# A change to a kernel

A Trainium2 kernel in Tile. Each change is traced through the code before it is run; then its result is given, and at the end why.

## The reference

~~~python
import numpy as np
def setup_inputs():
    batch, n_heads, seq_t, seq_s, channels = 8, 12, 512, 512, 64
    return {
        "x": np.random.randn(batch, n_heads, seq_t, channels).astype(np.float32),
        "y": np.random.randn(batch, n_heads, seq_s, channels).astype(np.float32),
    }
def reference(x: np.ndarray, y: np.ndarray) -> np.ndarray:
    return np.einsum('bhtc,bhsc->bhts', x, y).astype(np.float32)
import numpy as _np_drawn
_drawn = setup_inputs
def setup_inputs():
    _np_drawn.random.seed(105514959)
    return _drawn()
~~~

## The kernel

This version passes the check below.

~~~python
from contextlib import ExitStack
import concourse.bass as bass
import concourse.tile as tile
from concourse import bass_utils, mybir
from concourse._compat import with_exitstack
@with_exitstack
def kernel_body(
    ctx: ExitStack,
    tc: tile.TileContext,
    x: bass.AP,
    y: bass.AP,
    out: bass.AP,
):
    nc = tc.nc
    B, H, T, C = x.shape
    _, _, S, _ = y.shape
    P = 128
    G = 16
    Q = P // G
    R = T // Q
    NG = B * H // G
    NH = 2 * NG
    V = G // 4
    K = 8
    E = R // K
    D = 32
    SLOTS = 5
    TURNS = NH // 2
    SPLIT = V * NH - 2 * V + 1
    GROUP = 4
    MANY = 2
    BANKS = MANY * K + 2
    BEHIND = {SPLIT: range(3), SPLIT + 4: range(3, 5)}
    APART = ((32, 4, 0), (33, 4, 8), (52, 11, 16), (53, 11, 38))
    REST = 60
    TURN = 4 * V
    LANES = TURN // 2
    fp32 = mybir.dt.float32
    bf16 = mybir.dt.bfloat16
    u32 = mybir.dt.uint32
    COPY = mybir.ActivationFunctionType.Copy
    assert C == 2 * D and S == T and R == 2 * D and Q * V == D
    xv = x.rearrange("b h t c -> (b h t c)").rearrange("(g p n) -> g p n", p=P, n=R * C)
    yv = y.rearrange("b h t c -> (b h t c)").rearrange("(g p n) -> g p n", p=P, n=R * C)
    ov = out.rearrange("b h t s -> (b h t s)").rearrange(
        "(o u h q n) -> o h q u n", u=2, h=V, q=Q * E, n=K * S
    )
    wide = out.rearrange("b h t s -> (b h t s)").rearrange(
        "(o u g q n) -> o g q u n", u=2, g=V // 2, q=Q * E, n=2 * K * S
    )
    WIDE = [o for o in range(2 * V, V * NH) if o % (2 * V) >= 2 * V - 2]
    sb = ctx.enter_context(tc.tile_pool(name="sb", bufs=1))
    ps = ctx.enter_context(tc.tile_pool(name="ps", bufs=1, space=bass.MemoryType.PSUM))
    slot_row = sb.tile([P, SLOTS * K * S], fp32, name="slots")
    slots = [slot_row[:, i * K * S:(i + 1) * K * S] for i in range(SLOTS)]
    keep = sb.tile([P, (NG - 1) * R * D + (2 * NG - 1) * R // 2 * D], u32, name="keep")
    xks = [
        keep[:, i * R * D:(i + 1) * R * D].bitcast(bf16).rearrange("p (r c) -> p r c", c=C)
        for i in range(NG - 1)
    ]
    y_places = [
        keep[:, (2 * (NG - 1) + i) * R // 2 * D:(2 * (NG - 1) + i + 1) * R // 2 * D]
        for i in range(2 * NG - 1)
    ]
    ybs = [y_places[:NG - 1], y_places[NG - 1:]]
    x_wide = ybs[1][0].rearrange("p (k h w q) -> p k h w q", k=K, h=2, w=2)
    spare = sb.tile([P, 2, D], fp32, name="spare")
    xbs = [sb.tile([P, K * E * D], u32, name=f"xb{half}") for half in range(2)]
    xTs = [sb.tile([P, K * D * E], u32, name=f"xT{i}") for i in range(2)]
    yTs = [sb.tile([P, D * R // 2], u32, name=f"yT{i}") for i in range(2)]
    pms = [ps.tile([P, 4, S], fp32, name=f"pm{i}") for i in range(2)]
    engines = {"act": nc.scalar, "dve": nc.vector, "pool": nc.gpsimd, "pe": nc.tensor, "sp": nc.sync}
    sems, ticks, known, snaps, writer, readers = {}, {}, {e: {} for e in engines}, {}, {}, {}
    def need(name, points, known_by=None, held=None):
        best = {}
        for p, v in points:
            if known[name].get(p, 0) < v:
                best[p] = max(best.get(p, 0), v)
        for p, v in list(best.items()):
            if any(snaps[q, w].get(p, 0) >= v for q, w in best.items() if q != p):
                del best[p]
        if known_by is not None:
            assert all(p in dict(known_by) and v <= dict(known_by)[p] for p, v in best.items())
        for p, v in best.items():
            if held is not None:
                held.append((p, v))
            elif known_by is None:
                engines[name].wait_ge(sems[p], v)
            known[name][p] = v
            for q, w in snaps[p, v].items():
                known[name][q] = max(known[name].get(q, 0), w)
    lanes = {"act": ("act", *(f"ev{i}" for i in range(LANES))), "dve": ("dve", "tr")}
    def emit(name, make, reads=(), writes=(), dma=None, lane=None, known_by=None, held=None):
        points = [writer[r] for r in (*reads, *writes) if r in writer]
        points += [v for w in writes for v in readers.get(w, ())]
        if name == "pool" and name in ticks:
            points.append((name, ticks[name]))
        need(name, points, known_by, held)
        p, step = (lane or name, 1) if dma is None else (f"dma{dma}", 16)
        if p not in sems:
            sems[p] = tc.alloc_semaphore(p)
        if held is not None:
            held.append(make)
        elif make is not None:
            make().then_inc(sems[p], step)
        at = (p, ticks.get(p, 0) + step)
        ticks[p] = at[1]
        snaps[at] = {**known[name], p: at[1]}
        if dma is None:
            for q in lanes.get(name, (name,)):
                snaps[at][q] = ticks.get(q, 0)
        for r in reads:
            readers.setdefault(r, []).append(at)
        for w in writes:
            writer[w], readers[w] = at, []
    made_slots, loaded, held = [], {}, {}
    in_front = ["dve", "pool", "dve", "act"]
    def copy(name, dst, src, reads, writes):
        emit(
            name,
            lambda: nc.scalar.activation(dst, src, COPY)
            if name == "act"
            else engines[name].tensor_copy(dst, src),
            reads,
            writes,
        )
    def both(i):
        return [("slot", i, 0), ("slot", i, 1)]
    def slot():
        made_slots.append((len(made_slots) + 1) % SLOTS)
        return made_slots[-1]
    def load(n):
        i = loaded[n] = slot()
        emit(
            "sp",
            lambda: nc.sync.dma_start(slots[i], (yv if n % 2 else xv)[n // 2]),
            writes=both(i),
            dma=i,
        )
    def compress(n):
        i = loaded.pop(n)
        g = n // 2
        if n % 2 == 0:
            xk = g % (NG - 1)
            dst = xks[xk].rearrange("p r c -> p (r c)")
            copy("act", dst, slots[i], both(i), [("xk", xk)])
            return
        ys = slots[i].rearrange("p (r c) -> p r c", c=C)
        for half in range(2):
            b = g % (NG - 1 + half)
            yv2 = ybs[half][b].bitcast(bf16).rearrange("p (j c w) -> p j w c", j=R // 2, w=2)
            for ch in range(2):
                copy(
                    in_front[2 * half + ch],
                    yv2[ch * 64:(ch + 1) * 64],
                    ys[half * 64:(half + 1) * 64, :, ch * D:(ch + 1) * D].rearrange(
                        "p (j w) c -> p j w c", w=2
                    ),
                    both(i),
                    [("yb", half, b, ch)],
                )
    def mix(i, name, part):
        g, half = divmod(i, 2)
        ch, u = divmod(part, 2)
        lo = half * 64 + u * D
        xk = g % (NG - 1)
        xv2 = xbs[half].bitcast(bf16).rearrange("p (k e c u) -> p k e c u", k=K, e=E, u=2)
        copy(
            name,
            xv2[part * D:(part + 1) * D, :, :, :, u],
            xks[xk][lo:lo + D, :, ch * D:(ch + 1) * D].rearrange("p (e k) c -> p k e c", k=K),
            [("xk", xk)],
            [("xb", half, part)],
        )
    def transposes(i):
        g, half = divmod(i, 2)
        b = g % (NG - 1 + half)
        emit(
            "dve",
            lambda: nc.vector.transpose(
                xTs[half].rearrange("p (k r e) -> p k e r", k=K, e=E),
                xbs[half].rearrange("p (k e c) -> p k e c", k=K, e=E),
            ),
            [("xb", half, part) for part in range(4)],
            [("xT", half)],
        )
        emit(
            "dve",
            lambda: nc.vector.transpose(
                yTs[half].rearrange("p (r j) -> p j r", r=D),
                ybs[half][b].rearrange("p (j c) -> p j c", c=D),
            ),
            [("yb", half, b, ch) for ch in range(2)],
            [("yT", half)],
            lane=None if half and i > 1 else "tr",
        )
        if half and i > 1:
            emit(
                "dve",
                lambda: nc.vector.tensor_copy(
                    x_wide,
                    xTs[1].rearrange("p (k h q w) -> p k h w q", k=K, h=V, w=2)[:, :, V - 2:],
                ),
                [("xT", 1)],
                [("x_wide",)] + [("yb", 1, 0, ch) for ch in range(2)],
                lane="tr",
            )
    def products(o, k):
        i, half, pm = o // V, o // V % 2, k // 4
        emit("pe", None, [("xT", half), ("yT", half)] + [("x_wide",)] * (half and i > 1), [("pm", pm)],
             known_by=[(f"ev{(2 * o + pm - 2) % LANES}", i + 1), ("tr", i + 1)])
    def four(j, pm, wide):
        half, h = divmod(j, V)
        xT = xTs[half].bitcast(bf16).rearrange("p (k h m) -> p k h m", k=K, h=V)
        yT = yTs[half].bitcast(bf16)
        xw = ybs[1][0].bitcast(bf16).rearrange("p (k h w m) -> p k h w m", k=K, h=2, w=2)
        for b in range(4):
            if not wide:
                last = nc.tensor.matmul(
                    pms[pm][:, b, :], xT[:, 4 * pm + b, h, :], yT[:, h * S:(h + 1) * S],
                    start=True, stop=True,
                )
                continue
            for i in range(2):
                at = V - 2 + i
                last = nc.tensor.matmul(
                    pms[pm][i * 64:(i + 1) * 64, b, :], xw[:, 4 * pm + b, i, j % 2, :],
                    yT[:, at * S:(at + 1) * S],
                    start=True, stop=True,
                )
        return last
    def all_products():
        with nc.tensor.Fori(2, 2 * TURNS + 1, 2) as t:
            counts = nc.tensor.snap(t - 1), t
            def tile(j, wide=False):
                count = counts[j // V]
                if j % V == 0:
                    nc.tensor.wait_ge(sems["tr"], count)
                for pm in range(2):
                    nc.tensor.wait_ge(sems[f"ev{(2 * j + pm - 2) % LANES}"], count)
                    four(j, pm, wide).then_inc(sems["pe"], 1)
            for j in range(2 * V - 2):
                tile(j)
                for o in BEHIND:
                    if o % (2 * V) == j:
                        with nc.tensor.If(t == 2 * (o // (2 * V) + 1)):
                            for step in held[o]:
                                if callable(step):
                                    step().then_inc(sems["pe"], 1)
                                else:
                                    nc.tensor.wait_ge(sems[step[0]], step[1])
            for wide, turns in enumerate((t < 4, t > 2)):
                with nc.tensor.If(turns):
                    for j in range(2 * V - 2, 2 * V):
                        tile(j, bool(wide))
    kept = keep[:, :BANKS * S].bitcast(fp32)
    runs = kept[:, :MANY * K * S].rearrange("p (j n) -> p j n", j=MANY)
    picked = keep[:, 3 * NG * R // 2 * D:].bitcast(bf16)[:, :BANKS * 96].rearrange("p (b m) -> p b m", b=BANKS)
    def pick():
        half, h = divmod(SPLIT % (2 * V), V)
        xT = xTs[half].bitcast(bf16).rearrange("p (k h q u) -> p k h q u", k=K, h=V, u=2)[:, :, h, :, 0]
        under = [("yb", 1, b, ch) for b in range(NG - 3, NG - 1) for ch in range(2)]
        for at, (p, many, first) in enumerate(APART):
            emit(
                "dve",
                lambda: nc.vector.tensor_copy(
                    picked[:, :MANY * K, p:p + 4 * many - 3:4].rearrange("p (j k) e -> p j k e", j=MANY),
                    xT[:, :, first:first + MANY * many].rearrange("p k (j e) -> p j k e", j=MANY),
                ),
                [("xT", half)],
                [("picked", at)] + (under if at == 0 else []),
            )
        emit(
            "dve",
            lambda: nc.vector.tensor_copy(
                picked[:, MANY * K:, 32::4].rearrange("p b (r c) -> p b r c", c=4),
                xT[:, :, REST:].rearrange("p (c b) r -> p b r c", b=2),
            ),
            [("xT", half)],
            [("picked", len(APART))],
        )
    def pieces(o):
        half, h = divmod(SPLIT % (2 * V), V)
        yT = yTs[half].bitcast(bf16)
        held[o] = []
        for g in BEHIND[o]:
            pm = (g - BEHIND[o][0]) % 2
            banks = range(g * GROUP, min(BANKS, (g + 1) * GROUP))
            def make(banks=banks, pm=pm):
                for b, bank in enumerate(banks):
                    last = nc.tensor.matmul(
                        pms[pm][:96, b, :], picked[:, bank, :], yT[:, h * S:(h + 1) * S],
                        start=True, stop=True,
                    )
                return last
            emit(
                "pe", make, [("picked", at) for at in range(len(APART) + 1)] + [("yT", half)],
                [("pm", pm)], held=held[o],
            )
            copy(
                "act" if pm else "dve", kept[:96, banks[0] * S:(banks[-1] + 1) * S],
                pms[pm].rearrange("p j s -> p (j s)")[:96, :len(banks) * S],
                [("pm", pm)], [("xk", g)],
            )
        need("pe", [v for pm in range(2) for v in readers[("pm", pm)]], held=held[o])
    def step(at):
        to = spare[0:17:4, :, at * D // 2:(at + 1) * D // 2]
        emit(
            "pool",
            lambda: nc.gpsimd.dma_start(to, xv[0, 0:5].rearrange("p (a b c) -> p a b c", a=2, c=D)[:, :, 0, :D // 2]),
            dma="side",
        )
    def send():
        dst = ov[SPLIT // V, SPLIT % V][:, 0]
        for p, many, first in APART:
            name = "sp" if many == 4 else "pool"
            if first == APART[-1][2]:
                step(1)
            emit(
                name,
                lambda: engines[name].dma_start(
                    dst[first:first + MANY * many].rearrange("(j e) n -> e j n", j=MANY),
                    runs[p:p + 4 * many - 3:4],
                ),
                reads=[("xk", g) for g in range(NG - 1)],
                dma=made_slots[-1] if name == "sp" else "side",
            )
        emit(
            "sp",
            lambda: nc.sync.dma_start(
                dst[REST:].rearrange("r (c n) -> (r c) n", c=4), kept[32:93:4, MANY * K * S:]
            ),
            reads=[("xk", g) for g in range(NG - 1)],
            dma=made_slots[-1],
        )
    def store(o, s):
        i, h = divmod(o, V)
        to, src = ov[i, h], slots[s]
        if o in WIDE:
            second = o % 2
            to = wide[i, V // 2 - 1]
            if 0 < s + 1 - second < SLOTS:
                if second:
                    src = slot_row[:, (s - 1) * K * S:(s + 1) * K * S]
                    emit("sp", lambda: nc.sync.dma_start(to, src), reads=both(s - 1) + both(s), dma=s)
                return
            to = to[:, :, second * K * S:(second + 1) * K * S]
        if o == SPLIT:
            to, src = to[:, 1], src[1::2]
        emit("sp", lambda: nc.sync.dma_start(to, src), reads=both(s), dma=s)
    def result(o, s):
        for k in range(0, K, 4):
            pm = k // 4
            products(o, k)
            emit(
                "act",
                lambda: nc.scalar.activation(
                    slots[s][:, k * S:(k + 4) * S], pms[pm].rearrange("p j s -> p (j s)"), COPY
                ),
                [("pm", pm)],
                [("slot", s, pm)],
                lane=f"ev{(2 * o + pm) % LANES}",
            )
        if o < V * NH - 1:
            store(o, s)
    def prepare(i):
        if i < NH:
            transposes(i)
        if i + 1 < NH:
            for part in range(4):
                mix(i + 1, "dve", part)
    with tc.tile_critical(sync_engine=mybir.EngineType.Pool) as work:
        for at in (LANES - 2, LANES - 1):
            sems[f"ev{at}"] = tc.alloc_semaphore(f"ev{at}")
            ticks[f"ev{at}"] = 1
            nc.scalar.sem_inc(sems[f"ev{at}"], 1)
        for g in range(SLOTS):
            load(g)
        step(0)
        for half, name in enumerate(("dve", "pool")):
            emit(
                name,
                lambda: engines[name].memset(xbs[half], 0.0),
                writes=[("xb", half, part) for part in range(4)],
            )
        front = []
        for n in range(2 * NG):
            if n == 11:
                result(3, slot())
            compress(n)
            mix(n // 4, "pool", n % 4)
            if n == 4:
                transposes(0)
            if n < 5:
                load(n + SLOTS)
            elif n in (6, 8):
                load(n // 2 + 7)
            elif n < 10:
                front.append(slot())
            if n > 7 and n < 11:
                result(n - 8, front[n - 8])
            if n == 9:
                transposes(1)
        prepare(2)
        for o in range(V, V * NH):
            result(o, slot())
            if o in BEHIND:
                pieces(o)
            if o == max(BEHIND):
                send()
            if o % V == V - 1:
                prepare(o // V + 2)
            if o == SPLIT - V - 1:
                pick()
        all_products()
    with tc.tile_critical() as rest:
        need("dve", [(p, ticks[p]) for p in ("dmaside", *(f"dma{i}" for i in range(SLOTS)))])
    tc.add_manual_dep(
        rest, work.name,
        mybir.DependencyInfo(mybir.DependencyClass.NoSync, mybir.DependencyReason.DATA),
        reason="the transfers are awaited behind the work",
    )
    last = nc.sync.dma_start(wide[NH - 1, V // 2 - 1][:, :, K * S:], slots[made_slots[-1]])
    tc.add_manual_dep(
        last.ins, rest.name,
        mybir.DependencyInfo(mybir.DependencyClass.NoSync, mybir.DependencyReason.DATA),
        reason="the other transfers are awaited while the last store runs",
    )
_INS = ['x', 'y']
_OUTS = [((8, 12, 512, 512), 'float32')]
def kernel(**inputs):
    import numpy as _np
    import concourse.bacc as _bacc
    import concourse.tile as _tile
    from concourse import mybir as _mybir
    from concourse.bass_utils import run_bass_kernel_spmd as _run
    nc = _bacc.Bacc("TRN2", target_bir_lowering=False, num_devices=1)
    arrays, args = {}, []
    for name in _INS:
        a = _np.ascontiguousarray(inputs[name])
        if a.dtype.kind in "iu":
            a = a.astype(_np.int64)
        arrays[f"in_{name}_dram"] = a
        args.append(nc.dram_tensor(f"in_{name}_dram", a.shape, _mybir.dt.from_np(a.dtype), kind="ExternalInput").ap())
    for i, (shape, dtype) in enumerate(_OUTS):
        dt = _mybir.dt.from_np(_np.dtype(dtype))
        args.append(nc.dram_tensor(f"out_{i}_dram", shape, dt, kind="ExternalOutput").ap())
    with _tile.TileContext(nc) as tc:
        kernel_body(tc, *args)
    r = _run(nc, [arrays], core_ids=[0])
    got = tuple(r.results[0][f"out_{i}_dram"] for i in range(len(_OUTS)))
    return got[0]
~~~

## The check

Each version is built for the chip and then run in the instruction-level simulator with its race detector on. The run must end, and the outputs must be finite and agree with the reference within bounds. A version can fail by a data race, a semaphore race, a deadlock, NaN or inf, wrong values, a read of memory that it has not written, or a refusal by the build. The simulator fills memory that was never written with NaN and refuses most reads of bytes that still belong to an earlier tile. Tile gives a tile its slot at its first write; tiles of one tag take their slots in the order in which the code first writes them, while other ready work may be reordered; a deadlock over slots is found when the kernel is built.

## Change 1, to the kernel above

~~~diff
--- before.py
+++ after.py
@@ -249,7 +249,7 @@
                                     step().then_inc(sems["pe"], 1)
                                 else:
                                     nc.tensor.wait_ge(sems[step[0]], step[1])
-            for wide, turns in enumerate((t < 4, t > 2)):
+            for wide, turns in enumerate((t % 10 == 2, t % 10 > 2)):
                 with nc.tensor.If(turns):
                     for j in range(2 * V - 2, 2 * V):
                         tile(j, bool(wide))
~~~

### Trace

1. The diff has one hunk, in `all_products`. The pair `(t < 4, t > 2)` that picks the form of the last two tiles of a turn becomes `(t % 10 == 2, t % 10 > 2)`. It governs, inside `tile(j, bool(wide))` for j = 6 and 7, the matmuls into `pms[0]` and `pms[1]`, the waits on the `ev` lanes and the increments of `pe`. No buffer, shape or other semaphore is altered.

2. Constants. B·H = 96 and G = 16 give NG = 6, NH = 12, V = 4, TURNS = 6, LANES = 8, SPLIT = 48 − 8 + 1 = 41. `nc.tensor.Fori(2, 2 * TURNS + 1, 2)` runs t = 2, 4, 6, 8, 10, 12. Turn t covers the eight results o = 4(t − 2) to 4(t − 2) + 7.

3. Old conditions: t = 2 takes the narrow form, and t = 4 to 12 take the wide one; each turn takes exactly one. New conditions, with t % 10 = 2, 4, 6, 8, 0, 2:
 - t = 2: first true, second false, narrow, as before.
 - t = 4, 6, 8: first false, second true, wide, as before.
 - t = 10: remainder 0; `0 == 2` is false and `0 > 2` is false, so neither body runs.
 - t = 12: remainder 2, narrow instead of wide.

4. Is the remainder of a loop register a legal expression on the tensor queue? The code already forms `t - 1` and compares `t` with constants, and expressions are lowered to register operations. Whether the remainder is among them is not shown by the printed lines. The values in step 3 hold if it is accepted; a small chance of a refusal stays open.

5. First turns, t = 2 to 8. Each tile runs `four(j, pm, wide).then_inc(sems["pe"], 1)` for two pm, so a turn adds 16. After four turns `pe` = 64, the same as before the change. Nothing differs through there, so no new access or order arises.

6. Turn t = 10, o = 32 to 39. The loop `for j in range(2 * V - 2)` runs j = 0 to 5 and adds 12, so `pe` = 76. The held steps cannot add to it: `BEHIND` has keys 41 and 45, and their `If` asks for t == 2·(41 // 8 + 1) = 12 and 2·(45 // 8 + 1) = 12. Tiles j = 6 and 7, results 38 and 39, are skipped with their four increments.

7. What does the scalar queue expect? `products(o, k)` calls `emit("pe", None, ...)`, which counts one tick without an instruction, two per result. The tick for o = 38, pm = 0 is 2·38 + 1 = 77. No held pieces were counted before it, since `pieces(41)` comes later. The activation in `result(38, ...)` reads `("pm", 0)`, whose writer is (pe, 77), so `need` emits a wait for `pe` ≥ 77. The scalar queue had known only up to 76 from result 37, so the wait is not dropped.

8. Could the tensor queue supply tick 77 from the next turn? At t = 12, counts are (11, 12). Tile j = 0 first waits `tr` ≥ 11. `tr` rises once per i, and its eleventh tick comes from `transposes(10)`, issued after result 35, whose products are done; this wait can be met.

9. The next line, `wait_ge(sems[f"ev{(2 * j + pm - 2) % LANES}"], count)` with j = 0, pm = 0, is `ev6` ≥ 11. Lane 6 is incremented by results with 2o % 8 = 6, that is o = 3, 7, ..., 35, 39, 43, 47, plus the initial `sem_inc`. After result 35 it is 1 + 9 = 10. The eleventh is the activation of o = 39, pm = 0.

10. That activation stands behind result 38 on the scalar queue, which waits for `pe` ≥ 77. The Trainium skill states in its PSUM page that the ScalarE queue is strict FIFO, so 39 cannot overtake 38. The tensor queue holds at `ev6` = 10 with `pe` = 76, and nothing else increments `pe`. The two wait on each other for ever.

11. The narrow form at t = 12 would read `xTs[1]`, with `x_wide` unused, and results 46 and 47 would go into places the stores read as the wide layout. That turn never gets past its first tile, so it has no effect on what is met first.

12. Weighing: the circular wait follows from counts alone and holds on every schedule. A wrong layout at t = 12 lies behind it, and an unsupported remainder at build time is only a possibility. The forecast is a hang in the simulator at turn t = 12, with scalar waiting for `pe` 77 and tensor for `ev6` 11.

Verdict before the run: it deadlocks (chance of passing: 2 in 100).

### Result

The version deadlocked.

~~~text
DeadlockException: Deadlock detected!
simulate(): machine quiescent with 43 timeline(s) still parked — deadlock:
  core 0 I-548: parked on SemWait { wait: SyncWait { sync_type: semaphore, id: 112, ant_name: Some("pe"), wait_mode: sem_ge_imm, wait_value: Some(77), wait_reg: None }, receive_overhead_ns: 4 }
  core 0 I-558: parked on SemWait { wait: SyncWait { sync_type: semaphore, id: 101, ant_name: Some("ev7"), wait_mode: sem_ge_imm, wait_value: Some(11), wait_reg: None }, receive_overhead_ns: 0 }
  core 0 I-561: parked on SemWait { wait: SyncWait { sync_type: semaphore, id: 112, ant_name: Some("pe"), wait_mode: sem_ge_imm, wait_value: Some(80), wait_reg: None }, receive_overhead_ns: 7 }
  core 0 I-621: parked on SemWait { wait: SyncWait { sync_type: semaphore, id: 108, ant_name: Some("dve"), wait_mode: sem_ge_imm, wait_value: Some(74), wait_reg: None }, receive_overhead_ns: 8 }
  core 0 I-647: parked on SemWait { wait: SyncWait { sync_type: semaphore, id: 100, ant_name: Some("ev6"), wait_mode: sem_ge_reg, wait_value: None, wait_reg: Some("PE_tmp_643") }, receive_overhead_ns: 29 }
[cut]
~~~

## Why change 1 failed

Another version passed the same check. Against the failing version (the hunks that bear on the fault; 3 others are left out):

~~~diff
--- before.py
+++ after.py
@@ -48,7 +48,7 @@
     wide = out.rearrange("b h t s -> (b h t s)").rearrange(
         "(o u g q n) -> o g q u n", u=2, g=V // 2, q=Q * E, n=2 * K * S
     )
-    WIDE = [o for o in range(2 * V, V * NH) if o % (2 * V) >= 2 * V - 2]
+    WIDE = [o for o in range(2 * V, V * NH - 2 * V) if o % (2 * V) >= 2 * V - 2]
     sb = ctx.enter_context(tc.tile_pool(name="sb", bufs=1))
     ps = ctx.enter_context(tc.tile_pool(name="ps", bufs=1, space=bass.MemoryType.PSUM))
     slot_row = sb.tile([P, SLOTS * K * S], fp32, name="slots")
@@ -249,7 +249,7 @@
                                     step().then_inc(sems["pe"], 1)
                                 else:
                                     nc.tensor.wait_ge(sems[step[0]], step[1])
-            for wide, turns in enumerate((t % 10 == 2, t % 10 > 2)):
+            for wide, turns in enumerate((t % (2 * TURNS - 2) == 2, t % (2 * TURNS - 2) != 2)):
                 with nc.tensor.If(turns):
                     for j in range(2 * V - 2, 2 * V):
                         tile(j, bool(wide))
@@ -420,7 +416,7 @@
         mybir.DependencyInfo(mybir.DependencyClass.NoSync, mybir.DependencyReason.DATA),
         reason="the transfers are awaited behind the work",
     )
-    last = nc.sync.dma_start(wide[NH - 1, V // 2 - 1][:, :, K * S:], slots[made_slots[-1]])
+    last = nc.sync.dma_start(ov[NH - 1, V - 1], slots[made_slots[-1]])
     tc.add_manual_dep(
         last.ins, rest.name,
         mybir.DependencyInfo(mybir.DependencyClass.NoSync, mybir.DependencyReason.DATA),
~~~

The new pair `(t % 10 == 2, t % 10 > 2)` does not cover every turn. The turns are t = 2, 4, 6, 8, 10, 12. At t = 10 the remainder is 0, so both entries are false and `tile(6)` and `tile(7)`, results 38 and 39, issue no matmul and none of their four `then_inc(sems["pe"], 1)`.

Four full turns give `pe` = 64, and six tiles of t = 10 give 76. The scalar queue still counts two ticks per result, and the copy of result 38 waits for 77: I-548. The tensor queue goes on to t = 12 and waits for `ev6` at `counts[0]` = 11: I-647. Lane 6 holds 1 + 9 = 10, and its next increment is the copy of result 39, behind that of 38. The deciding rule is in the code: the counted ticks must be matched by issued increments.

In the repair, `t % (2 * TURNS - 2) != 2` is the exact complement of `== 2`, so t = 10 takes the wide form and its four increments return. That cures it. In the passing original, `t < 4` and `t > 2` also covered each turn once.

A chip would hang as well: the missing increments are missing from the program, and the Trainium skill's PSUM page calls the ScalarE queue strict FIFO.

The trace in hindsight. Steps 6 to 10 decided it: `pe` at 76, the wait for 77, and `ev6` at 10 against 11 all recount, and the message prints 77 in I-548 and `ev6` in I-647. The doubt in step 4 is settled: the remainder built and ran. The second fault of step 11, the narrow form at t = 12 under a wide layout, was not run. The passing version also runs t = 12 narrow, but does not have that fault: its `WIDE` stops below `V * NH - 2 * V` = 40, so 46 and 47 are narrow in the bookkeeping too, and its last store goes to `ov[NH - 1, V - 1]`.

To carry over. When a change rewrites a pair of conditions that choose between two bodies in a device loop, evaluate both for every turn, remainder 0 included, and compare the increments issued with the ticks that the other queues count.
